# A change to a kernel

A Trainium2 kernel in raw Bass. Each change is traced through the code before it is run; then its result is given, and at the end why.

## The inputs

From the reference program:

~~~python
D_MODEL = 1024
BATCH = 1
SEQ = 1024
DEPTH = 1
D_MIX = D_MODEL
D_POOL = D_MIX // 4
POOL_WINDOWS = (2, 4, 8, 16)
N_POOL_GROUPS = len(POOL_WINDOWS)
POOL_GROUP = D_POOL // N_POOL_GROUPS
D_RWKV = D_MIX - D_POOL
HEAD_SIZE = 64
N_RWKV_HEADS = D_RWKV // HEAD_SIZE
D_DECAY_LORA = 64
D_AAA_LORA = 64
D_GATE_LORA = 128
D_RWKV_IN = 3 * D_RWKV + D_DECAY_LORA + D_AAA_LORA + D_GATE_LORA
D_IN = D_POOL + D_RWKV_IN
N_GROUPS = 4
EXPERTS_PER_GROUP = 8
N_EXPERTS = N_GROUPS * EXPERTS_PER_GROUP
TOP_K = 2
D_EXPERT = D_MODEL // 4
ROW_BLOCK = 128
LN_EPS = 1e-5
LNX_EPS = 64e-5
DEEPNORM_ALPHA = (2.0 * DEPTH) ** 0.25
DEEPNORM_BETA = (8.0 * DEPTH) ** -0.25
DEPTH_2 = 2
CTX_LEN = 256
GRID_W = 64
Q_BLOCK = 128
ROPE_THETA = 10000.0
NORM_EPS = 1e-6
N_MIXERS = 2
GQA_HEADS = 16
GQA_KV_HEADS = 4
GQA_GROUP = GQA_HEADS // GQA_KV_HEADS
GQA_HEAD_DIM = 64
GQA_WIDTH = GQA_HEADS * GQA_HEAD_DIM
GQA_KV_WIDTH = GQA_KV_HEADS * GQA_HEAD_DIM
GQA_CTX_COLS = 2 * GQA_KV_WIDTH
def setup_inputs(seed=0):
    out = dict(first_inputs(seed))
    for name, value in second_inputs(seed + 1).items():
        if name != "x":
            out[name + "_2"] = value
    return out
def setup_inputs(seed=0):
    import zlib
    import numpy as np
    out = dict(_drawn_inputs(seed))
    spreads = {}
    factors = {'w_up': 3.086,
     'a0': 4.536,
     'k_k': 4.469,
     'k_a': 3.454,
     'lnx_b': 8.0,
     'ln1_b': 3.837,
     'router_group_b': 7.924,
     'router_expert_b': 8.0,
     'ln2_b': 5.457,
     'ctx_2': 8.0,
     'c_ctx_2': 3.705,
     'l0_b_mod_2': 8.0,
     'l0_norm_2': 8.0,
     'l0_q_norm_2': 8.0,
     'l0_k_norm_2': 8.0,
     'l1_b_mod_2': 8.0,
     'l1_norm_2': 8.0,
     'l1_kv_a_norm_2': 8.0,
     'l1_q_a_norm_2': 8.0,
     'l1_w_q_b_2': 4.369,
     'l1_q_norm_2': 8.0,
     'l1_k_nope_norm_2': 8.0,
     'l1_k_rope_norm_2': 8.0}
    for name, (base, spread) in spreads.items():
        noise = np.random.default_rng([zlib.crc32(name.encode()), seed]).standard_normal(out[name].shape)
        drawn = base * np.exp(spread * noise) if base else spread * noise
        out[name] = __import__('jax').numpy.asarray(drawn.astype(out[name].dtype))
    for name, factor in factors.items():
        out[name] = (out[name] * factor).astype(out[name].dtype)
    return out
~~~

## The kernel

This version passes the check below. Parts that the changes do not touch are left out, as marked.

~~~python
import itertools
import math
from contextlib import ExitStack
import numpy as np
import concourse.bass as bass
from concourse import mybir
F32 = mybir.dt.float32
I32 = mybir.dt.int32
U32 = mybir.dt.uint32
ALU = mybir.AluOpType
ACT = mybir.ActivationFunctionType
AX = mybir.AxisListType.X
P = 128
S = 1024
D = 1024
NT = S // P
ALPHA = 2.0 ** 0.25
CDEC = math.exp(-0.5)
# ... lines 19 to 56 left out
def rope_tables():
    out = []
    for rot in (64, 32):
        rows = S // 64
        row = np.repeat(np.arange(rows, dtype=np.float32), 64)
        col = np.tile(np.arange(64, dtype=np.float32), rows)
# ... lines 63 to 71 left out
        out.append(np.concatenate([np.cos(ang), sn], axis=-1).astype(np.float32))
    return np.ascontiguousarray(np.concatenate(out, axis=-1))
# ... lines 74 to 86 left out
    def wait_ge(self, sem, value):
        if value > 0 and self.known.get(id(sem), 0) < value:
            self.known[id(sem)] = value
            self.e.wait_ge(sem, value)
# ... lines 91 to 95 left out
        self.sb = ctx.enter_context(nc.sbuf_tensor("sb", [P, SBN], F32))
# ... lines 97 to 122 left out
def weave(a, b):
    a, b, out, seen = list(a), list(b), [], set()
    while a or b:
        if a:
# ... lines 127 to 129 left out
            else:
                out.append(st)
        if b:
# ... lines 133 to 135 left out
            else:
                out.append(b.pop(0))
# ... lines 138 to 142 left out
def mixers(k, a, dr, c_tok):
# ... lines 144 to 185 left out
    at = k.f(at_o, 16 * 384).rearrange("p (u s t) -> p u s t", u=16, s=3)
# ... lines 187 to 190 left out
    G = [k.f(sm_o + 256, 128), k.f(sm_o + 384, 128)]
# ... lines 192 to 202 left out
    dve_out, act_out, pool_out = k.flags("dve_out", "act_out", "pool_out")
# ... lines 204 to 211 left out
    t = dict(raw=FREE, poolout=FREE, mix=FREE, prep_end=[FREE], scan_end=FREE, groups_end=FREE, fin=FREE, yfree=FREE,
             bv=FREE, sam=FREE, ym=FREE, Gu=FREE, G=FREE)
# ... lines 214 to 221 left out
    rows = [("mu_shift", 0, 20), ("w0", 20, 6), ("a0", 26, 6), ("k_k", 32, 6), ("k_a", 38, 6),
            ("r_k", 44, 6), ("lnx_g", 50, 6), ("lnx_b", 56, 6), ("pool_scale", 62, 2)]
    for name, r0, n in rows:
# ... lines 225 to 277 left out
    def pe_program(kind, *x):
# ... lines 279 to 386 left out
        elif kind == "scan_r":
# ... lines 388 to 391 left out
            for n in ("zr", "tok0", "tok1", "G"):
                pe.wait_ge(*t[n])
            if c:
                pe.e.matmul(R[:, 0:128], zr[:, c, 0, :], G[c % 2], start=True, stop=False, skip_group_check=True)
# ... lines 396 to 410 left out
        elif kind == "scan_y":
# ... lines 412 to 420 left out
            if c:
                pe.e.matmul(Y, G[c % 2], zr[:, c, 1, :], start=True, stop=False, skip_group_check=True)
# ... lines 423 to 431 left out
        elif kind == "fin_mean":
# ... lines 433 to 436 left out
            t["mean", half] = summed.at
# ... lines 438 to 553 left out
    def dve_program(kind, *x):
# ... lines 555 to 733 left out
        elif kind == "scan_y":
            f, c = x
            if c < 7:
                g1, gsx = G[(c + 1) % 2], Gs[c % 2]
# ... lines 738 to 750 left out
                free[4] = t["G"] = t["Gu"] = scan_v.at
            t["ymp"] = t["ym"]
        elif kind == "fin_mean":
            f, half = x
            dve.wait_ge(*t["mean", half])
# ... lines 756 to 798 left out
    def pool_ahead(kind, *x):
# ... lines 800 to 807 left out
        elif kind == "scan_r":
            f, c = x
            if 0 < c < 7:
                pool.wait_ge(*t["G"])
                pool.wait_ge(*t["fc"])
                pool.e.tensor_scalar(Gs[c % 2], G[c % 2], fc[:, 16 + c:17 + c], None, ALU.mult).then_inc(*scan_p.up())
# ... lines 814 to 861 left out
        cc_in, act_out = k.flags("cc_in", "act_out")
# ... lines 863 to 906 left out
def out_and_norm(k, a, dr, c_tok):
# ... lines 908 to 933 left out
    product, turned, dve_out, pool_out, evac_a, evac_v = k.flags("product", "turned", "dve_out", "pool_out", "evac_a", "evac_v")
# ... lines 935 to 951 left out
    t["rows"] = row_in.at
# ... lines 953 to 961 left out
    def pe_program(kind, *x):
# ... lines 963 to 983 left out
        elif kind == "route":
            n = x[0]
            pe.wait_ge(*t["hTready"])
            pe.wait_ge(*t["rows"])
# ... lines 988 to 992 left out
    def act_program(kind, *x):
# ... lines 994 to 1000 left out
        elif kind == "modulation":
            made.append(Modulation(k, a, dr))
    def dve_program(kind, *x):
# ... lines 1004 to 1016 left out
        elif kind == "scale":
# ... lines 1018 to 1021 left out
            dve.wait_ge(*t["rows"])
# ... lines 1023 to 1045 left out
def experts(k, a, dr, c_tok, mod):
# ... lines 1047 to 1075 left out
    sp.e.dma_start(dr["rows"].rearrange("(p b) o -> p (b o)", p=P), zero[:, 0:NBLK]).then_inc(*rows_io.up(16))
# ... lines 1077 to 1195 left out
    def pool_scatter(t_dst):
# ... lines 1197 to 1199 left out
        for c in range(16):
            pool.e.indirect_dma_start(
                out=dr["rows"], out_offset=bass.IndirectOffsetOnAxis(ap=desti[:, c:c + 1].bitcast(U32), axis=0),
# ... lines 1203 to 1233 left out
    sp.e.dma_start(rw[0:NBLK, :], dr["rows"].rearrange("(b p) o -> b (p o)", p=P)).then_inc(*rows_io.up(16))
# ... lines 1235 to 1281 left out
    for b in range(NBLK + 1):
        if b < NBLK:
            order.append(("gate", b))
        if b:
            order.append(("hid", b - 1))
        if b < NBLK:
            if b + 1 < NBLK:
                order.append(("turn", b + 1))
            order.append(("up", b))
        if b:
            order.append(("down", b - 1))
# ... lines 1293 to 1302 left out
        elif kind in ("gate", "up"):
# ... lines 1304 to 1460 left out
CTX = 2
NTT = CTX + NT
# ... lines 1463 to 1491 left out
class Feed:
    def __init__(self, k, srcs, xbuf, junk, small, hTs, columns, banks):
# ... lines 1494 to 1499 left out
        self.slot, self.t, self.place = {}, {}, {}
        self.x_in = k.flags("x_in0", "x_in1")
        self.squared, self.mean, self.root, self.divided, self.turned, self.out_v, self.out_a = k.flags(
            "f_squared", "f_mean", "f_root", "f_divided", "f_turned", "f_out_v", "f_out_a")
    def sp_load(self, key):
        s = self.slot[key] = self.loads % 2
# ... lines 1506 to 1509 left out
    def act_square(self, key):
        act, s = self.k.act, self.slot[key]
        act.wait_ge(*self.t["x", key])
        act.wait_ge(*self.junk_free)
        act.wait_ge(*self.squared.at)
        act.e.activation(self.junk, self.x[s], ACT.Square, accum_out=self.small[s]).then_inc(*self.squared.up())
        self.t["sq", key] = self.squared.at
    def dve_mean(self, key):
        s = self.slot[key]
        self.k.dve.wait_ge(*self.t["sq", key])
        dve_inv_rms(self.k, self.small[s], self.small[s], 1.0 / D, self.mean)
        self.t["mean", key] = self.mean.at
    def pool_root(self, key):
        self.k.pool.wait_ge(*self.t["mean", key])
        pool_root(self.k, self.small[self.slot[key]], self.root)
        self.t["root", key] = self.root.at
    def dve_divide(self, key):
        s = self.slot[key]
# ... lines 1528 to 1530 left out
    def pe_turn(self, key, h):
        k, s = self.k, self.slot[key]
        if h == 0:
            self.place[key] = self.turns % len(self.hTs)
# ... lines 1535 to 1542 left out
    def dve_turn(self, key, side):
        k, b, col, p = self.k, self.banks[0], self.columns.cols[side], self.place[key]
# ... lines 1545 to 1551 left out
    def act_turn(self, key, side):
        k, b, col, p = self.k, self.banks[-1], self.columns.cols[side], self.place[key]
# ... lines 1554 to 1567 left out
class Pairs:
# ... lines 1569 to 1596 left out
    def act_exp(self, g, b):
# ... lines 1598 to 1602 left out
        self.t["exp", g, b] = self.expd.at
# ... lines 1604 to 1607 left out
    def pe_turn(self, g, u):
        k, nk = self.k, self.pairs[g][2]
        k.pe.wait_ge(*self.free6)
        for j, x in enumerate(self.part(g, u)):
            b, c = x // nk, x % nk
            k.pe.wait_ge(*self.t["exp", g, b])
# ... lines 1614 to 1640 left out
def gqa(k, a, dr, c_tok):
# ... lines 1642 to 1658 left out
    V = new(2560).rearrange("p (c f) -> p c f", c=NTT)
# ... lines 1660 to 1682 left out
    feed = Feed(k, srcs, xb, jk, small, [hT, ogT], columns, (4, 5))
    kv_in, q_in, g_in, o_in, gates_in, row_in = k.flags("wo_in0", "wo_in1", "wo_in2", "wo_in3", "wo_in4", "par_in")
    res_in, out_st = k.flag("ew_in0"), k.flag("ew_in1")
    product, turned, normed, evac_v, evac_a, rooted, squared = k.flags(
# ... lines 1687 to 1697 left out
    order = [("load", 0), ("load", 1), ("columns",), ("weights",), ("square", 0), ("mean", 0), ("divide", 0), ("turn", 0),
             ("load", 2), ("square", 1), ("mean", 1), ("divide", 1)]
    for i in range(NTT):
        if i + 1 < NTT:
            order += [("turn", i + 1)]
        if i + 3 < NTT:
            order += [("load", i + 3)]
        if i + 2 < NTT:
            order += [("square", i + 2), ("mean", i + 2), ("divide", i + 2)]
# ... lines 1707 to 1712 left out
    order += [("kturn", NTT - 1)]
    def pe_keys(kind, i=None):
# ... lines 1715 to 1717 left out
        elif kind == "kv":
            p = feed.place[i]
# ... lines 1720 to 1734 left out
    def act_keys(kind, i=None):
        if kind == "columns":
            columns.act_load()
        elif kind == "square":
# ... lines 1739 to 1741 left out
        elif kind == "ksquare":
# ... lines 1743 to 1745 left out
            act.e.activation(heads4(tmp[:, 0:256]), heads4(k.bank(i % 2)[:, 0:256]), ACT.Square).then_inc(*squared.up())
            t["ksq"] = squared.at
# ... lines 1748 to 1751 left out
    def dve_keys(kind, i=None):
        if kind == "columns":
            columns.dve_scale()
        elif kind == "mean":
            feed.dve_mean(i)
        elif kind == "divide":
            feed.dve_divide(i)
        elif kind == "turn":
            feed.dve_turn(i, side(i))
        elif kind == "ksquare":
            dve.wait_ge(*t["ksq"])
            dve.e.tensor_reduce(ss[:, 0:4], heads4(tmp[:, 0:256]), AX, ALU.add).then_inc(*normed.up())
            dve.wait_ge(*normed.at)
            dve_inv_rms(k, rs[:, 0:4], ss[:, 0:4], 1.0 / 64, normed)
            t["kmean"] = normed.at
        elif kind == "kscale":
            dve.wait_ge(*t["kroot"])
            dve.wait_ge(*row_in.at)
            dve.wait_ge(*t["kfree", i % 2])
            dve.e.tensor_tensor(heads4(kb(i)), heads4(k.bank(i % 2)[:, 0:256]), bc(rs[:, 0:4], 2, 64), ALU.mult).then_inc(*normed.up())
            t["ksrc"] = normed.at
            dve.wait_ge(*normed.at)
            dve.e.tensor_tensor(heads4(kb(i)), heads4(kb(i)), bc(kn, 1, 4), ALU.mult).then_inc(*normed.up())
            t["k", i] = normed.at
        elif kind == "kadd":
            dve.wait_ge(*t["krot"])
            dve.e.tensor_tensor(heads4(kb(i)), heads4(kb(i)), bc(rope[:, i - CTX, 0:64], 1, 4), ALU.mult).then_inc(*normed.up())
            dve.wait_ge(*normed.at)
            dve.e.tensor_tensor(heads4(kb(i)), heads4(kb(i)), heads4(tmp[:, 256:512]), ALU.add).then_inc(*normed.up())
            t["k", i] = normed.at
        elif kind == "kturn":
            dve.wait_ge(*t["kturn"])
            dve.e.tensor_copy(kT[:, :, P * i:P * i + P], k.bank(6)[:, 0:256].rearrange("p (a t) -> p a t", a=2)).then_inc(*evac_v.up())
            t["kT"] = free[6] = evac_v.at
    def pool_keys(kind, i=None):
        if kind == "mean":
            feed.pool_root(i)
        elif kind == "ksquare":
            pool.wait_ge(*t["kmean"])
            pool_root(k, rs[:, 0:4], rooted)
            t["kroot"] = rooted.at
        elif kind == "kcos":
            pool.wait_ge(*t["k", i])
            pool_rotate(k, heads4(kb(i)), heads4(tmp[:, 256:512]), rope[:, i - CTX, 64:128], 4, 64, rotated)
            t["krot"] = rotated.at
    def sp_keys(kind, i=None):
        if kind == "load":
            feed.sp_load(i)
        elif kind == "weights":
            sp.wait_ge(*columns.loaded)
            sp.e.dma_start(wkv, wv[:, :, 0:512]).then_inc(*kv_in.up(16))
            for s in range(2):
                sp.e.dma_start(gates[s], dr["mod"][0, s, 2 * D:3 * D].partition_broadcast(P)).then_inc(*gates_in.up(16))
            sp.e.dma_start(qn, a["l0_q_norm_2"].partition_broadcast(P)).then_inc(*row_in.up(16))
            sp.e.dma_start(kn, a["l0_k_norm_2"].partition_broadcast(P)).then_inc(*row_in.up(16))
            sp.e.dma_start(rope, a["c_rope"].rearrange("(n p) c -> p n c", p=P)[:, :, 0:128]).then_inc(*row_in.up(16))
        elif kind == "kv" and i in (0, 2, 4):
            sp.wait_ge(*t["kv"])
            if i == 0:
                sp.e.dma_start(wq, wv[:, :, 512:1536]).then_inc(*q_in.up(16))
            elif i == 2:
                sp.e.dma_start(wg, wv[:, :, 1536:2560]).then_inc(*g_in.up(16))
            else:
                for aa in range(2):
                    for b in range(2):
                        sp.e.dma_start(wo[64 * b:64 * b + 64, 4 * aa:4 * aa + 4, :],
                                       a["l0_w_out_2"].rearrange("(a b j d) n -> a b d j n", a=2, b=2, j=4)[aa, b]).then_inc(*o_in.up(16))
    walk(order, pe_keys, act_keys, dve_keys, pool_keys, sp_keys)
    feed.banks = (5,)
    feed.junk, feed.junk_free = tmp, t["k", NTT - 1]
    feed.hTs, feed.h_free = [hT], [product.at]
    t["qb"] = turned.at
    for tok in (normed.at, evac_v.at, evac_a.at, feed.out_v.at, feed.out_a.at):
        pe.wait_ge(*tok)
    for tok in (product.at, turned.at, feed.squared.at):
        sp.wait_ge(*tok)
    dve.wait_ge(*row_in.at)
    dve.e.tensor_scalar(qn, qn, -0.125, None, ALU.mult).then_inc(*normed.up())
    t_qn = normed.at
    st = Pairs(k, NTT, 8, lambda n: CTX if n < CTX else NTT, Pb, mx, rsum)
# ... lines 1832 to 1841 stand in the diff
            out.append([("qe", n, half)])
        return out
    def gate_slots(n):
        out = []
        for half in range(2):
            out += [[("mmg", n, half, kk)] for kk in range(8)] + [[("ge", n, half)]]
        out[1].append(("qsquare", n))
        out[3].append(("qsum", n))
        out[5].append(("qscale", n))
        out[6].append(("qnorm", n))
        if n >= CTX:
            out[12].append(("qcos", n))
            out[13].append(("qadd", n))
        out[-1].append(("silu", n))
        return out
    def out_slots(n):
        out = []
        for half in range(2):
            out += [[("mmo", n, half, kk)] for kk in range(8)] + [[("oe", n, half)]]
        out[-1].append(("store", n))
        return out
    def gate_turns(n):
        return [[("res", n), ("gT", n, 0)], [("gTe", n, 0), ("gT", n, 1)], [("gTe", n, 1)]]
    def joined(*lists):
        out = []
        for steps in lists:
            if out:
                out[-1] = out[-1] + steps[0]
                out += steps[1:]
            else:
# ... lines 1872 to 1891 stand in the diff
            if g + 1 < G:
                n, p, _ = st.pairs[g + 1]
                if p == 0:
                    yield from (s for slot in todo[place * len(todo) // max(last, 1):] for s in slot)
                    todo, place, last = window(n), 0, sum(places(x) for x in range(g, g + 8))
                yield ("score", g + 1)
            if g > 0:
# ... lines 1899 to 1906 stand in the diff
                        yield ("pturn", g, u)
# ... lines 1908 to 1913 stand in the diff
        for tok in ready:
            pe.wait_ge(*tok)
        pe.wait_ge(*free[5])
        ins = pe.e.matmul(k.bank(5), lhs[:, kk, :], w[:, kk, 512 * half:512 * half + 512], start=kk == 0, stop=kk == 7)
        if kk == 7:
            ins.then_inc(*product.up())
            t["mm"] = product.at
    def pe_score(g):
        n, p, nk = st.pairs[g]
        aa, j = p // 4, p % 4
        if g:
            pe.wait_ge(*st.t["exp", g - 1, 1])
        pe.wait_ge(*t["qT", n, aa])
        pe.wait_ge(*t["kT"])
        pieces = [(0, 0, 256), (1, 0, 256)] if nk == CTX else [(0, 0, 512), (1, 256, 768), (0, 1024, 1280), (1, 768, 1280), (0, 512, 1024), (1, 0, 256)]
        for x, (b, lo, hi) in enumerate(pieces):
            hs = slice(64 * b, 64 * b + 64)
            if x == 5:
                pe.wait_ge(*shared.at)
            ins = pe.e.matmul(k.ps[:, 1280 * b + lo:1280 * b + hi], qT[hs, aa, j, :], kT[hs, aa, lo:hi], start=True, stop=True, skip_group_check=True)
            if x == 2:
                ins.then_inc(*shared.up())
        ins.then_inc(*st.scored.up())
        st.t["scored", g] = st.scored.at
    def pe_program(kind, *x):
        if kind == "score":
            pe_score(*x)
        elif kind == "pturn":
            st.pe_turn(*x)
        elif kind == "weigh":
            aa = st.pairs[x[0]][1] // 4
            st.pe_weigh(x[0], lambda c, b: V[:, c, 128 * aa + 64 * b:128 * aa + 64 * b + 64])
        elif kind == "qturn":
            n, aa = x
            pe.wait_ge(*t["q", n])
            pe.wait_ge(*free[5])
            for j in range(4):
                ins = pe.e.transpose(k.bank(5)[:, 128 * j:128 * j + 128], qb[:, 512 * aa + 128 * j:512 * aa + 128 * j + 128], ident)
            ins.then_inc(*turned.up())
            t["qturn"] = t["qb"] = turned.at
        elif kind == "turnh":
            feed.pe_turn(*x)
        elif kind == "mmq":
            n, half, kk = x
            pe_product(hT, wq, half, kk, (q_in.at, feed.t["v", n], feed.t["a", n]))
        elif kind == "mmg":
            n, half, kk = x
            pe_product(hT, wg, half, kk, (g_in.at,))
            feed.h_free[0] = t["mm"]
        elif kind == "gT":
            n, h = x
            pe.wait_ge(*t["gate/sum", n, h])
            pe.wait_ge(*free[5])
            for j in range(4):
                kk = 4 * h + j
                ins = pe.e.transpose(k.bank(5)[:, 128 * j:128 * j + 128], gs[n % 2][:, 128 * kk:128 * kk + 128], ident)
            ins.then_inc(*turned.up())
            t["gturn"] = t["gs", n % 2] = turned.at
        elif kind == "mmo":
            n, half, kk = x
            pe_product(ogT, wo, half, kk, (o_in.at, t["gTe"]))
            t["ogT"] = t["mm"]
# ... lines 1976 to 1982 stand in the diff
            act.wait_ge(*st.t["pv", g])
            act.wait_ge(*t["OT", h])
            act.e.activation(OT[:, 4 * h:4 * h + 4, :], k.bank(7).rearrange("p (j t) -> p j t", j=4), ACT.Copy).then_inc(*evac_a.up())
            st.free7 = t["O", n, h] = evac_a.at
        elif kind == "square":
            feed.act_square(*x)
        elif kind == "turne" and x[1]:
            feed.act_turn(x[0], side(x[0]))
        elif kind == "qsquare":
            act.wait_ge(*t["qe"])
            act.wait_ge(*feed.junk_free)
            act.e.activation(t3, q3, ACT.Square).then_inc(*squared.up())
            t["qsq"] = squared.at
        elif kind == "silu":
            n = x[0]
            act.wait_ge(*t["ge"])
            act.e.activation(gs[n % 2], gs[n % 2], ACT.Silu).then_inc(*gated.up())
            t["gate", n] = gated.at
# ... lines 2001 to 2007 stand in the diff
            dve.wait_ge(*st.t["exp", g, 1])
            dve.e.reciprocal(rin[:, 8 * h:8 * h + 8], rsum[:, 8 * h:8 * h + 8]).then_inc(*normed.up())
            t["1/sum"] = normed.at
        elif kind == "gTe":
            n, h = x
            dve.wait_ge(*t["gturn"])
            dve.wait_ge(*t["O", n, h])
            dve.wait_ge(*t["ogT"])
            dve.e.tensor_tensor(ogT[:, 4 * h:4 * h + 4, :], OT[:, 4 * h:4 * h + 4, :], k.bank(5).rearrange("p (j t) -> p j t", j=4), ALU.mult).then_inc(*evac_v.up())
            t["gTe"] = t["OT", h] = free[5] = evac_v.at
        elif kind == "qTe":
            n, aa = x
            dve.wait_ge(*t["qturn"])
            last = 8 * n - 1 if aa else 8 * n - 5
            if last >= 0:
                dve.wait_ge(*st.t["scored", last])
            dve.e.tensor_copy(qT[:, aa, :, :], k.bank(5).rearrange("p (j t) -> p j t", j=4)).then_inc(*evac_v.up())
            t["qT", n, aa] = free[5] = evac_v.at
        elif kind == "mean":
            feed.dve_mean(*x)
        elif kind == "divide":
            feed.dve_divide(*x)
        elif kind == "turne" and not x[1]:
            feed.dve_turn(x[0], side(x[0]))
        elif kind == "qe":
            n, half = x
            dve.wait_ge(*t["mm"])
            dve.wait_ge(*t["qb"])
            dve.e.tensor_copy(q3[:, 8 * half:8 * half + 8, :].rearrange("p (j b) d -> p b j d", b=2),
                              k.bank(5).rearrange("p (b j d) -> p b j d", b=2, j=4)).then_inc(*evac_v.up())
            t["qe"] = free[5] = evac_v.at
        elif kind == "ge":
            n, half = x
            dve.wait_ge(*t["mm"])
            dve.wait_ge(*t["gs", n % 2])
            dve.e.tensor_copy(gs[n % 2][:, 512 * half:512 * half + 512].rearrange("p (j b d) -> p b j d", b=2, j=4),
                              k.bank(5).rearrange("p (b j d) -> p b j d", b=2, j=4)).then_inc(*evac_v.up())
            t["ge"] = free[5] = evac_v.at
        elif kind == "qsum":
            dve.wait_ge(*t["qsq"])
            dve.e.tensor_reduce(ss, t3, AX, ALU.add).then_inc(*normed.up())
            dve.wait_ge(*normed.at)
            dve_inv_rms(k, rs, ss, 1.0 / 64, normed)
            t["qmean"] = normed.at
        elif kind == "qscale":
            dve.wait_ge(*t["qroot"])
            dve.e.tensor_tensor(q3, q3, bc(rs, 2, 64), ALU.mult).then_inc(*normed.up())
            t["qscaled"] = normed.at
        elif kind == "qnorm":
            n = x[0]
            dve.wait_ge(*t["qscaled"])
            dve.wait_ge(*t_qn)
            dve.e.tensor_tensor(q3, q3, bc(qn, 1, 16), ALU.mult).then_inc(*normed.up())
            t["q", n] = feed.junk_free = normed.at
        elif kind == "qcos":
            n = x[0]
            dve.wait_ge(*t["qrot"])
            dve.e.tensor_tensor(q3, q3, bc(rope[:, n - CTX, 0:64], 1, 16), ALU.mult).then_inc(*normed.up())
            t["qcos"] = normed.at
        elif kind == "qadd":
            n = x[0]
            dve.wait_ge(*t["qcos"])
            dve.e.tensor_tensor(q3, q3, t3, ALU.add).then_inc(*normed.up())
            t["q", n] = feed.junk_free = normed.at
        elif kind == "oe":
            n, half = x
# ... lines 2074 to 2079 stand in the diff
    def pool_program(kind, *x):
        if kind == "consume":
            n, h, g = x
            v = gs[n % 2][:, 512 * h:512 * h + 512].rearrange("p (i d) -> p i d", i=8)
            pool.wait_ge(*t["1/sum"])
            pool.wait_ge(*t["gate", n])
            pool.e.tensor_tensor(v, v, bc(rin[:, 8 * h:8 * h + 8], 2, 64), ALU.mult).then_inc(*rooted.up())
            t["gate/sum", n, h] = rooted.at
        elif kind == "mean":
            feed.pool_root(*x)
        elif kind == "qsum":
            pool.wait_ge(*t["qmean"])
            pool_root(k, rs, rooted)
            t["qroot"] = rooted.at
        elif kind == "qnorm" and x[0] >= CTX:
            pool.wait_ge(*t["q", x[0]])
            pool_rotate(k, q3, t3, rope[:, x[0] - CTX, 64:128], 16, 64, rotated)
            t["qrot"] = rotated.at
        elif kind == "store":
            pool.wait_ge(*t["oe"])
            pool.wait_ge(*t["res"])
            pool.e.tensor_tensor(jk, jk, tmp, ALU.add).then_inc(*rooted.up())
            feed.junk_free = t["sum"] = rooted.at
    def sp_program(kind, *x):
        if kind == "load":
            feed.sp_load(*x)
        elif kind == "res":
            sp.wait_ge(*t["out"])
            sp.e.dma_start(jk, srcs[x[0]]).then_inc(*res_in.up(16))
            t["res"] = res_in.at
        elif kind == "store":
            sp.wait_ge(*t["sum"])
            sp.e.dma_start(dsts[x[0]], jk).then_inc(*out_st.up(16))
            t["out"] = out_st.at
    walk(everything(), pe_program, act_program, dve_program, pool_program, sp_program)
def mla(k, a, dr, out, c_tok):
    pe, act, dve, pool, sp = k.pe, k.act, k.dve, k.pool, k.sp
    free = k.free
    ident = k.f(C_ID, 128)
    o = O_P1
    def take(n):
        nonlocal o
        o += n
        return o - n
    def new(n):
        return k.f(take(n), n)
    kvaT = new(2560).rearrange("p (k t) -> p k t", k=2)
    qaT = new(3072).rearrange("p (k t) -> p k t", k=3)
    G = new(8192).rearrange("p (n d) -> p n d", n=8)
    big = take(15360)
    wi = k.f(big, 8 * 1696).rearrange("p (k n) -> p k n", k=8)
    kT = k.f(big, 10240, 96).rearrange("p (h t) -> p h t", h=8)
    V = k.f(big + 10240, 5120).rearrange("p (c f) -> p c f", c=NTT)
    wo = [new(1024) for _ in range(4)] + [k.f(big + 1024 * i, 1024) for i in range(4)]
    ph_o = take(4352 + 5120)
    wkb = k.f(ph_o, 2048).rearrange("p (k n) -> p k n", k=2)
    wqb = k.f(ph_o + 2048, 2304).rearrange("p (k n) -> p k n", k=3)
    Pb = [k.f(ph_o + 4352, 2560), k.f(ph_o + 6912, 2560)]
    OT = new(512).rearrange("p (j t) -> p j t", j=4)
    qk = new(1024)
    tmp = new(1024)
    q_T = new(1024)
    gate = new(1024)
    kr = new(320).rearrange("p (c d) -> p c d", c=NTT)
    rope = new(512).rearrange("p (n c) -> p n c", n=8)
    cols = [new(16).rearrange("p (q k) -> p q k", q=2) for _ in range(2)]
    qn, knn, krn = new(96), new(64), new(32)
    kvn, qan = new(256), new(384)
    rs, ss, mx, rsum, rin = (new(16) for _ in range(5))
    small = [new(1), new(1)]
    xb = [k.f(ph_o, 1024), k.f(ph_o + 1024, 1024)]
    hT = k.f(ph_o + 2048, 1024).rearrange("p (k t) -> p k t", k=8)
    jk = k.f(ph_o + 3072, 1024)
    res = [k.f(ph_o, 1024), k.f(ph_o + 1024, 1024)]
    yo = [k.f(ph_o + 2048, 1024), k.f(ph_o + 3072, 1024)]
    ctxv = dr["ctx1"].rearrange("(n p) d -> n p d", p=P)
    x2v = dr["x2"].rearrange("(n p) d -> n p d", p=P)
    srcs = [ctxv[0], ctxv[1]] + [x2v[i] for i in range(NT)]
    wv = a["l1_w_in_2"].rearrange("(p k) n -> p k n", k=8)
    wov = a["l1_w_out_2"].rearrange("(k p) n -> k p n", p=P)
# ... lines 2160 to 2163 left out
    feed = Feed(k, srcs, xb, jk, small, [hT, q_T.rearrange("p (k t) -> p k t", k=8)], columns, (4, 5))
    kv_in, q_in, g_in, row_in, gates_in = k.flags("wo_in0", "wo_in1", "wo_in2", "par_in", "wo_in4")
    o_in, o2_in, wk_in, wq_in = k.flags("wo_in3", "wo_in5", "wo_in6", "wo_in7")
    product, turned, normed, evac_v, evac_a, rooted, squared = k.flags(
# ... lines 2168 to 2176 left out
    order = [("load", 0), ("load", 1), ("columns",), ("weights",), ("square", 0), ("mean", 0), ("divide", 0), ("weights2",),
             ("turn", 0), ("load", 2), ("square", 1), ("mean", 1), ("divide", 1)]
    for i in range(NTT):
        if i + 1 < NTT:
            order += [("turn", i + 1)]
        if i + 3 < NTT:
            order += [("load", i + 3)]
        if i + 2 < NTT:
            order += [("square", i + 2), ("mean", i + 2), ("divide", i + 2)]
# ... lines 2186 to 2188 left out
        if i == NTT - 2:
# ... lines 2190 to 2193 left out
    order += [("latturn", NTT - 1)]
    def pe_latents(kind, i=None):
# ... lines 2196 to 2198 left out
        elif kind == "product":
            p = feed.place[i]
# ... lines 2201 to 2239 left out
    def act_latents(kind, i=None):
        if kind == "columns":
            columns.act_load()
        elif kind == "square":
# ... lines 2244 to 2251 left out
        elif kind == "kvsquare":
            act.wait_ge(*t["kvp"])
            act.wait_ge(*t["sq"])
            act.e.activation(tmp[:, 0:256], k.bank(0)[:, 0:256], ACT.Square, accum_out=ss[:, 0:1]).then_inc(*squared.up())
            t["kvsq"] = squared.at
        elif kind == "krsquare":
# ... lines 2258 to 2260 left out
            act.e.activation(one(tmp[:, 512:544]), one(k.bank(0)[:, 256:288]), ACT.Square).then_inc(*squared.up())
            t["krsq"] = squared.at
        elif kind == "qasquare":
            act.wait_ge(*t["qap"])
            act.wait_ge(*t["kr"])
            act.e.activation(tmp[:, 0:384], k.bank(1)[:, 0:384], ACT.Square, accum_out=ss[:, 2:3]).then_inc(*squared.up())
            t["qasq"] = squared.at
        elif kind == "silu":
            act.wait_ge(*t["gp"])
            act.e.activation(G[:, i - CTX, :], k.ps[:, 1024:2048], ACT.Silu).then_inc(*gated.up())
            t["G"] = free[2] = gated.at
    def dve_latents(kind, i=None):
        if kind == "columns":
            columns.dve_scale()
        elif kind == "mean":
            feed.dve_mean(i)
        elif kind == "divide":
# ... lines 2278 to 2284 left out
        elif kind == "kvsquare":
            dve.wait_ge(*t["kvsq"])
            dve_inv_rms(k, rs[:, 0:1], ss[:, 0:1], 1.0 / 256, normed)
            t["mean"] = normed.at
# ... lines 2289 to 2297 left out
        elif kind == "krsquare":
# ... lines 2299 to 2302 left out
            t["mean"] = normed.at
# ... lines 2304 to 2318 left out
        elif kind == "qasquare":
            dve.wait_ge(*t["qasq"])
            dve_inv_rms(k, rs[:, 2:3], ss[:, 2:3], 1.0 / 384, normed)
            t["mean"] = normed.at
# ... lines 2323 to 2330 left out
    def pool_latents(kind, i=None):
        if kind == "mean":
            feed.pool_root(i)
        elif kind in ("kvsquare", "krsquare", "qasquare"):
            j = ("kvsquare", "krsquare", "qasquare").index(kind)
            pool.wait_ge(*t["mean"])
# ... lines 2337 to 2342 left out
    def sp_latents(kind, i=None):
        if kind == "load":
# ... lines 2345 to 2359 left out
        elif kind == "weights3":
            for tok in (product.at, feed.turned.at, feed.squared.at, feed.t["v", NTT - 1], feed.t["a", NTT - 1]):
# ... lines 2362 to 2371 left out
    end1 = [product.at, turned.at, feed.turned.at, normed.at, evac_v.at, evac_a.at, gated.at, feed.out_v.at, feed.out_a.at, feed.squared.at]
# ... lines 2373 to 2388 left out
    def queries(hh, n):
# ... lines 2390 to 2396 left out
        yield from rest(2)
        yield ("qsum", n)
        yield from rest(2)
# ... lines 2400 to 2402 left out
        yield from rest(3)
        yield ("qadd", hh, n)
        yield None
    def q_turn(hh, n, half):
        yield ("qturn", hh, n, half)
        yield None
        yield ("qTe", hh, n, half)
        yield None
    def keys(hh):
        bg = queries(hh, 0)
        for c in range(NTT):
# ... lines 2414 to 2416 left out
            if c:
                yield from (("kscale", c - 1), ("vcopy", c - 1))
            yield from (("ksquare", c), ("ksum", c))
            for _ in range(3):
                yield from slots(bg)
        if hh == 0:
            yield ("wk", 1)
        yield ("kturn", NTT - 2)
        yield from (("kscale", NTT - 1), ("vcopy", NTT - 1))
        yield from (s for s in bg if s)
        yield from (s for s in q_turn(hh, 0, 0) if s)
        yield ("kturn", NTT - 1)
    def pe_program(kind, *x):
# ... lines 2430 to 2462 left out
        elif kind == "qturn":
# ... lines 2464 to 2469 left out
            t["qturn"] = turned.at
        elif kind == "score":
            pe_score(t["st"], *x)
        elif kind == "pturn":
# ... lines 2474 to 2477 left out
        elif kind == "gT":
# ... lines 2479 to 2481 left out
            for j in range(4):
                c0 = 512 * hh + 128 * j
                ins = pe.e.transpose(k.bank(5)[:, 128 * j:128 * j + 128], G[:, n, c0:c0 + 128], ident)
            ins.then_inc(*turned.up())
            t["gturn"] = turned.at
    def pe_score(st, g, b, x):
        n, p, _ = st.pairs[g]
        h = 2 * p + b
        if g:
            pe.wait_ge(*st.t["exp", g - 1, b])
            if (b, x) == (0, 2):
                pe.wait_ge(*st.t["exp", g - 1, 1])
# ... lines 2494 to 2499 left out
    def act_program(kind, *x):
# ... lines 2501 to 2507 left out
        elif kind == "ksquare":
# ... lines 2509 to 2513 left out
            act.e.activation(key_square(c), key_source(c)[:, :, 0:64], ACT.Square).then_inc(*squared.up())
            t["ksq", c] = squared.at
# ... lines 2516 to 2522 left out
        elif kind == "qTe" and x[2]:
            act_turn_out(*x)
        elif kind == "qsquare":
            act.wait_ge(*t["qe"])
            act.wait_ge(*t["tmp"])
            act.e.activation(t8, q8, ACT.Square).then_inc(*squared.up())
            t["qsq"] = squared.at
        elif kind == "exp":
            t["st"].act_exp(*x)
        elif kind == "pturn" and x[1]:
# ... lines 2533 to 2539 left out
    def act_turn_out(hh, n, half):
        act.wait_ge(*t["qturn"])
# ... lines 2542 to 2544 left out
        t["qk"] = t["qturn"]
    def dve_turn_out(hh, n, half):
        dve.wait_ge(*t["qturn"])
# ... lines 2548 to 2550 left out
        t["qk"] = t["qturn"]
    def dve_program(kind, *x):
# ... lines 2553 to 2607 left out
        elif kind == "qTe" and not x[2]:
# ... lines 2609 to 2611 left out
        elif kind == "pturn" and not x[1]:
            t["st"].dve_turn(*x)
        elif kind == "consume":
            hh, n, g = x
            dve.wait_ge(*t["st"].t["exp", g, 1])
# ... lines 2617 to 2619 left out
        elif kind == "gTe":
# ... lines 2621 to 2623 left out
            dve.e.tensor_tensor(G[:, n, 512 * hh:512 * hh + 512].rearrange("p (j t) -> p j t", j=4), OT,
                                k.bank(5).rearrange("p (j t) -> p j t", j=4), ALU.mult).then_inc(*evac_v.up())
            t["og"] = t["OT"] = free[5] = evac_v.at
    def pool_program(kind, *x):
# ... lines 2628 to 2649 left out
        elif kind == "consume":
            hh, n, g = x
            v = G[:, n, 512 * hh:512 * hh + 512].rearrange("p (i d) -> p i d", i=8)
            pool.wait_ge(*t["1/sum"])
            pool.wait_ge(*t["G"])
# ... lines 2655 to 2663 left out
    def finish(hh, n, seen):
        while seen["consumed"] < n + 1:
            yield None
        yield from rest(2)
# ... lines 2668 to 2671 left out
    def window(hh, n, seen):
        yield from q_turn(hh, n, 1)
        if n:
            yield from finish(hh, n - 1, seen)
        if n + 1 < NT:
            yield from queries(hh, n + 1)
            while seen["scored"] < 4 * n + 1:
                yield None
            yield from q_turn(hh, n + 1, 0)
    def attention(hh):
# ... lines 2682 to 2684 left out
        for g in range(-1, G_):
            more = g + 1 < G_
            if more and st.pairs[g + 1][1] == 0:
                yield from (s for s in bg if s)
                bg = window(hh, st.pairs[g + 1][0], seen)
                if g < 0:
                    for _ in range(2):
                        yield from slots(bg)
            for u in range(6):
                if g >= 0 and u != 3:
                    yield ("pturn", g, u - u // 4)
                if more:
                    yield ("score", g + 1, u // 3, u % 3)
                if g >= 0:
                    yield from slots(bg)
            if more:
                seen["scored"] = g + 1
                yield from (("exp", g + 1, 0), ("exp", g + 1, 1))
            if g >= 0:
                yield from slots(bg)
# ... lines 2705 to 2708 left out
                for _ in range(3):
                    yield from slots(bg)
        yield from (s for s in bg if s)
        yield from (s for s in finish(hh, NT - 1, seen) if s)
# ... lines 2713 to 2715 left out
    for hh in range(2):
# ... lines 2717 to 2721 left out
        st = t["st"] = Pairs(k, NT, 4, lambda n: NTT, Pb, mx, rsum)
# ... lines 2723 to 2727 left out
        free[0] = free[1] = free[2] = free[3] = free[4] = st.t["exp", 4 * NT - 1, 1]
# ... lines 2729 to 2737 left out
    def pe_out(kind, i):
# ... lines 2739 to 2742 left out
        for half in range(2):
            pe.wait_ge(*free[2 * s + half])
            for kk in range(8):
                ins = pe.e.matmul(k.bank(2 * s + half), G[:, i, P * kk:P * kk + P], wo[kk][:, 512 * half:512 * half + 512], start=kk == 0, stop=kk == 7)
# ... lines 2747 to 2791 left out
def program(nc, a, out):
    dr = {}
    for name, shape in (("mix", [8, P, S]), ("h", [S, D]), ("rows", [NBLK * P, 1]), ("ys", [NBLK * P, D]), ("x1", [S, D]), ("x2", [S, D]),
# ... lines 2795 to 2810 left out
def kernel(**inputs):
    import numpy as _np
    import concourse.bacc as _bacc
    from concourse import mybir as _mybir
    from concourse.bass_utils import run_bass_kernel_spmd as _run
# ... lines 2816 to 2827 left out
~~~

## The check

Each version is built for the chip and then run in the instruction-level simulator with its race detector on. The run must end, and the outputs must be finite and agree with the reference within bounds. A version can fail by a data race, a semaphore race, a deadlock, NaN or inf, wrong values, a read of memory that it has not written, or a refusal by the build. The simulator fills memory that was never written with NaN and refuses most reads of bytes that still belong to an earlier tile.

## Change 1, to the kernel above

~~~diff
--- before.py
+++ after.py
@@ -1832,10 +1832,8 @@
     st.p_free = [product.at, product.at]
     for h in range(2):
         t["OT", h] = FREE
-    def rows_of(n):
-        return [[("square", n)], [("mean", n)], [("divide", n)]]
     def query_slots(n):
-        out = [[("turnh", n, 0)], [("turne", n, 0), ("turnh", n, 1)], [("turne", n, 1)]]
+        out = [[("turnh", n, 0)], [], [("turne", n, 0), ("turnh", n, 1)], [], [("turne", n, 1)]]
         for half in range(2):
             for kk in range(8):
                 out.append([("mmq", n, half, kk)])
@@ -1872,20 +1870,29 @@
                 out += steps
         return out
     def window(n):
-        turn1, turn0 = [[("qturn", n, 1)], [("qTe", n, 1)]], [[("qturn", n + 1, 0)], [("qTe", n + 1, 0)]]
-        rows = [[("load", n + 2)] if n + 2 < NTT else []] + rows_of(n + 1) if n + 1 < NTT else [[]]
-        if n == 0:
-            return rows + joined(turn1, query_slots(n + 1), gate_slots(n + 1), turn0)
+        turn1, turn0 = [[("qturn", n, 1)], [], [("qTe", n, 1)]], [[("qturn", n + 1, 0)], [], [("qTe", n + 1, 0)]]
         if n + 1 == NTT:
-            return joined(turn1, [[]] * 12, gate_turns(n - 1), out_slots(n - 1))
-        q, o = query_slots(n + 1), out_slots(n - 1)
-        return rows + joined(turn1, q[:12], gate_turns(n - 1), q[12:], gate_slots(n + 1), o[:9], turn0, o[9:])
+            out = joined(turn1, [[]] * 12, gate_turns(n - 1), out_slots(n - 1))
+        elif n == 0:
+            out = joined(turn1, query_slots(n + 1), gate_slots(n + 1), turn0)
+        else:
+            q, o = query_slots(n + 1), out_slots(n - 1)
+            out = joined(turn1, q[:14], gate_turns(n - 1), q[14:], gate_slots(n + 1), o[:9], turn0, o[9:])
+        if n + 2 < NTT:
+            out[0].append(("load", n + 2))
+            for place, name in ((-16 if n else -9, "square"), (-13 if n else -6, "mean"), (-9 if n else -3, "divide")):
+                out[place].append((name, n + 2))
+        return out
     def places(g):
         return max(st.parts(g), 2) if g >= 0 else 2
+    def exp_at(g, b):
+        return 1 + b if places(g) > 2 else 0
     def everything():
         G = len(st.pairs)
         yield from (("load", 0), ("load", 1))
-        for slot in rows_of(0) + joined(query_slots(0), gate_slots(0), [[("qturn", 0, 0)], [("qTe", 0, 0)]]):
+        for n in range(2):
+            yield from (("square", n), ("mean", n), ("divide", n))
+        for slot in joined(query_slots(0), gate_slots(0), [[("qturn", 0, 0)], [("qTe", 0, 0)]]):
             yield from slot
         todo, place, last = [], 0, 0
         for g in range(-1, G + 1):
@@ -1899,8 +1906,6 @@
                 yield ("weigh", g - 1)
                 if (g - 1) % 4 == 3:
                     yield ("consume", st.pairs[g - 1][0], (g - 1) // 4 % 2, g - 1)
-            if g + 1 < G:
-                yield from (("exp", g + 1, 0), ("exp", g + 1, 1))
             if g < G:
                 for u in range(places(g)):
                     if g >= 0 and u < st.parts(g):
@@ -1908,6 +1913,10 @@
                     for slot in todo[place * len(todo) // last:(place + 1) * len(todo) // last]:
                         yield from slot
                     place += 1
+                    if g + 1 < G and u == exp_at(g, 0):
+                        yield ("exp", g + 1, 0)
+                    if g + 1 < G and u == exp_at(g, 1):
+                        yield ("exp", g + 1, 1)
         for slot in joined(gate_turns(NTT - 1), out_slots(NTT - 1)):
             yield from slot
     def pe_product(lhs, w, half, kk, ready):
@@ -1976,7 +1985,7 @@
     def act_program(kind, *x):
         if kind == "exp":
             st.act_exp(*x)
-        elif kind == "pturn" and x[1] > 1:
+        elif kind == "pturn" and x[1] < 2:
             st.act_turn(*x)
         elif kind == "consume":
             n, h, g = x
@@ -2001,7 +2010,7 @@
     def dve_program(kind, *x):
         if kind == "score":
             st.dve_max(*x)
-        elif kind == "pturn" and x[1] < 2:
+        elif kind == "pturn" and x[1] > 1:
             st.dve_turn(*x)
         elif kind == "consume":
             n, h, g = x
@@ -2074,6 +2083,7 @@
             hs = slice(512 * half, 512 * half + 512)
             dve.wait_ge(*t["mm"])
             dve.wait_ge(*feed.junk_free)
+            dve.wait_ge(*feed.squared.at)
             dve.wait_ge(*gates_in.at)
             dve.e.tensor_tensor(tmp[:, hs], k.bank(5), gates[side(n)][:, hs], ALU.mult).then_inc(*evac_v.up())
             t["oe"] = free[5] = evac_v.at
~~~

### Trace

1. Inventory of the diff.
 - `rows_of` is removed. `query_slots` grows from 21 to 23 slots through two empty ones.
 - `window`: `turn1` and `turn0` gain an empty slot each. The row work (`square`, `mean`, `divide`) moves from row n+1 at the head to row n+2 at negative places. The cut moves from `q[:12]` to `q[:14]`. Buffers: `tmp` (as `feed.junk`), `small`, the two x slots.
 - `exp_at` is added, and `everything` prepares rows 0 and 1 up front.
 - `exp` of g+1 moves from before the places loop into it. It touches Pb, `rsum` and banks 0 to 4.
 - ACT takes `pturn` with u < 2 and DVE takes u > 1 (bank 6 evacuation).
 - `oe` gains `dve.wait_ge(*feed.squared.at)` before it writes `tmp`.

2. Removed name. `rows_of` was called in `window` and `everything`, and both calls are replaced. `q[:14]` holds 5 turn slots, 8 `mmq` of half 0 and `qe`, so the cut still falls between complete groups on bank 5. The empty slots reorder nothing.

3. Slot counts.
 - Window 0 is 3 + 22 + 17 + 2 = 44 slots.
 - Windows 1 to 8 are 3 + 13 + 2 + 8 + 17 + 8 + 2 + 8 = 61.
 - Window 9 is 3 + 11 + 2 + 17 = 33.
 - Do the appends hit a shared list? `[[]] * 12` repeats one object, but only in window 9, where `n + 2 < NTT` is false. Elsewhere every slot is a fresh literal or the sum made by `out[-1] + steps[0]`.

4. Negative places for n ≥ 1. From the end:
 - -1 is `oe` half 1 with `store`, and -9 is `qTe` with `mmo` (1,0).
 - -10 is empty, and -11 is `oe` half 0 with `qturn`.
 - -19 is `mmo` (0,0) with `silu`.

 So `square` n+2 sits with `mmo` (0,3), `mean` with `mmo` (0,6), and `divide` after `qTe`. In window 0, -3 is the last gate slot with `qturn`, so -9 is gate slot 11, after `qnorm` in slot 6.

5. Does the moved `square` write `tmp` while it is live? Assuming `t3` is the view of `tmp` (its definition is left out), the dangerous span runs from `qsquare` (gate slot 1) through `qadd` (slot 13, place -23). `qnorm` does set `junk_free` before Pool's rotation, so a square between `qnorm` and `qadd` would be exposed. At -16 it comes after `qadd`, whose line `t["q", n] = feed.junk_free = normed.at` is what `act_square` waits on. In window 0 row 1 is below CTX, so there is no rotation. `qnorm` is then the last to set `junk_free`.

6. The other side: `oe` half 0 at -11 writes `tmp` on DVE after ACT's square at -16. `junk_free` does not cover that write, but `mean` at -13 makes DVE wait on `t["sq", key]`, and the added `dve.wait_ge(*feed.squared.at)` orders it outright. In windows 8 and 9 that value has already been met.

7. Next `qsquare` against the square.
 - For n ≥ 1, `oe`, then `store` (`junk_free = t["sum"]`), then `qsquare` form a chain.
 - After window 0 there is no `oe`. `qsquare` 2 waits `t["qe"]`, which waits the product, which waits `feed.t["v", 2]` and `feed.t["a", 2]`. Row 2's turn needs its divide, which needs mean and square.
 - In the preamble, square 1 precedes `qsquare` 0. DVE waits for square 1 in `mean` 1 before it issues `qe` 0, so `qe` 0's increment cannot come earlier. Both are ordered by completion.

8. x slots and `small`. Loads 0 and 1 fill both slots, and load 2 is in window 0 slot 0. Load n+2 reuses row n's slot. Turns of row n were emitted one window earlier (preamble for row 0), and row n+1 lies in the other slot. Square n+2 waits `self.t["x", key]`. Part of `sp_load` is left out; load n+2 was at the head of window n before too, with row n's turns equally behind it. `small[s]` was last read by row n's divide, ahead of those turns. Row n+1 is divided in window n-1, before `turnh` (n+1,0).

9. Are tokens always made before they are read?
 - `exp`: `places(-1)` is 2, so `exp_at` returns 0 for both halves and both appear at u == 0. Context pairs have 4 chunks and image pairs 20; at the four transposes that one bank holds, that gives 1 part (2 places) and 5 parts. For 5, exp 0 comes after u = 1 and exp 1 after u = 2. Both are below 5, so exp g+1 is always emitted inside iteration g, ahead of `score` g+2 and `pturn` g+1. At g = 79 the guard `g + 1 < G` drops it.
 - `qTe` (n,1) is slot 2. Its reader, `score` 8n+4, is emitted after four iterations.
 - `gT` (n-1,1) is slot 16. The `consume` it needs is emitted at iteration 8n, when the first iteration has issued 61·5/40 = 7 slots (3 in window 2, 7 in window 1, 4 of 33 in window 9). It is therefore ready.

10. Can exp g+1 corrupt P of pair g now that some transposes precede it? The earlier order emitted exp g+1 before every `pturn` of g, so the P storage must already keep two pairs apart. Moving it later keeps the previous pair's transposes ahead of it. The body of `act_exp` is left out. `rsum`: the `consume` of pairs 0 to 3 comes at iteration 4, and the next first-half writer is pair 8, at iteration 7. Scores stay protected, since `pe_score` waits on `st.t["exp", g - 1, 1]`; ACT's queue is strict FIFO, as the Trainium skill says of the ScalarE queue, and exp 0 is still issued first.

11. Does swapping the evacuators break bank 6? `pe_turn` waits `self.free6` for every u. The bodies of `act_turn` and `dve_turn` are left out, but the same class serves `mla`, where ACT takes odd u and DVE even u, so neither is printed as tied to fixed parts. A context pair's only part now goes to ACT. Operands are PSUM to SBUF copies, legal on ScalarE and VectorE.

12. Deadlock. Every new wait names a token emitted earlier in the one walk order. Pool's `mean` follows DVE's, and `divide` follows Pool's root. SP's load n+2 stands behind store n-2, whose sum was emitted in the previous window. No cycle forms.

13. Weighing. No step ended in a fault. The riskiest new access is ACT's square into `tmp` between `qadd` and `oe`. It is closed by `act.wait_ge(*self.junk_free)` on one side and `dve.wait_ge(*feed.squared.at)` on the other. What remains is the unseen bodies of the turns and of `act_exp`. The forecast is a pass.

Verdict before the run: it passes the check (chance of passing: 86 in 100).

### Result

The version passed the check. It also gave the right result on a Trainium2 chip.

## Why change 1 passed

A near version failed with a data race:

~~~text
RaceCondition: Single-core race (core 0)
WRITE(sb) without proper synchronization with prior op READ(sb) which is DVE instruction #1456, but this WRITE is only synchronized with DVE instructions through #1453.
Prior Instruction I-13464 : DVE TensorReduce wait:S[act_out]>=120 out=[dt.float32@sb_set+52628:[[53000, 128], [1, 16]]] in=[dt.float32@sb_set+45284:[[53000, 128], [64, 16], [1, 64]]] op=AluOpType.add axis=AxisListType.X  update:S[dve_out]++1
[cut]
~~~

From that version to this one:

~~~diff
--- before.py
+++ after.py
@@ -1881,5 +1881,5 @@
         if n + 2 < NTT:
             out[0].append(("load", n + 2))
-            for place, name in ((-16, "square"), (-13, "mean"), (-9, "divide")):
+            for place, name in ((-16 if n else -9, "square"), (-13 if n else -6, "mean"), (-9 if n else -3, "divide")):
                 out[place].append((name, n + 2))
         return out
~~~

The easiest place to break is ACT's square of row n+2, which overwrites the junk buffer that the query path also uses for its squares. In window 0 the list has 44 slots and the gate slots start at index 24. The passing version puts `square` at -9, index 35, gate slot 11, after `qsum` (slot 3) and `qnorm` (slot 6). There `act.wait_ge(*self.junk_free)` picks up `t["q", n] = feed.junk_free = normed.at` from row 1's `qnorm`. That value follows the reduction through `qmean`, `qroot` and `qscaled`.

The near version used -16 in every window. In window 0 that is index 28, gate slot 4: after `qsum` is issued but before `qnorm` renews `junk_free`, so the square waits on an older token. The message's prior read is a DVE TensorReduce of 16 by 64 into 16 values, the shape of `dve.e.tensor_reduce(ss, t3, AX, ALU.add)`. The message does not print the writer; it is likely the square of row 2. Only the `if n else` places differ. For n ≥ 1, -16 of 61 is `mmo` (0,3), after `qadd` at -23.

The rule comes from the code: a token protects a buffer only if the buffer's last reader, or a step ordered after that reader (here `qnorm` after `qsum`), has set it before the writer's wait is emitted. The message shows the missing order.

The trace in hindsight. The forecast was right. Steps 4 and 5 decided it: they place window 0's square at gate slot 11, after `qnorm`, though step 5 does not single out the `qsum` read that the near version raced with.

Step 11 is false in "ACT takes odd u and DVE even u": `mla` tests `x[1]` for zero, so ACT takes 1 to 4 and DVE takes 0. Step 9 is false for window 9 in "`gT` (n-1,1) is slot 16": there it is slot 14, still after the 4 slots issued.

Steps 6 and 13 credit the added `squared` wait; `mean` at -13 already waits for that value, and `wait_ge` then emits nothing.

Steps 8, 10 and 11 rested partly on left-out bodies, step 9 on an inferred part count, and step 5 on the assumption that `t3` is a view of `tmp`, whose definition is left out. The pass shows no fault there in the simulator; the separate chip run was correct too.

To carry over. When a scratch-writing step moves to a fixed place counted from the end of a schedule, count that place for each window length, and check that the token the writer waits on has already been renewed by the buffer's last reader or by a step ordered after it.
